# A change to a kernel

A Trainium2 kernel in Tile. Each change is traced through the code before it is run; then its result is given, and at the end why.

## The inputs

From the reference program:

~~~python
D_MODEL = 1024
BATCH = 1
SEQ = 512
DEPTH = 1
DEC_BATCH = 1
DEC_SEQ = 64
PAST_LEN = 256
CHUNK = 64
Q_BLOCK = 128
EPS = 1e-6
SSD_HEADS = 8
SSD_HEAD_DIM = 64
SSD_WIDTH = SSD_HEADS * SSD_HEAD_DIM
SSD_GROUPS = 2
D_STATE = 128
CONV_W = 4
CONV_DIM = SSD_WIDTH + 2 * SSD_GROUPS * D_STATE
MLA_HEADS = 8
QK_NOPE = 64
QK_ROPE = 32
V_HEAD = 64
Q_LORA = 256
KV_LORA = 128
MLA_WIDTH = MLA_HEADS * V_HEAD
ROPE_BASE = 10000.0
MIX_WIDTH = SSD_WIDTH + MLA_WIDTH
S_Z = SSD_WIDTH
S_XBC = S_Z + CONV_DIM
S_DT = S_XBC + SSD_HEADS
S_Q = S_DT + Q_LORA
IN_PROJ = S_Q + KV_LORA + QK_ROPE
D_FF = -(-(8 * D_MODEL) // (3 * 256)) * 256
kernel_name = "hybrid_ssd_mla_streaming_step"
~~~

The reference program's inputs, by name, type and shape:

~~~text
x_prompt: float32 [1, 512, 1024]
x_sample: float32 [1, 64, 1024]
cache_mla_ckv: float32 [1, 1, 256, 128]
cache_mla_krope: float32 [1, 1, 256, 32]
state_ssm: float32 [1, 1, 8, 64, 128]
state_conv: float32 [1, 1, 3, 1024]
w_in: float32 [1, 1024, 1960]
w_uq: float32 [1, 256, 768]
w_uk: float32 [1, 128, 8, 64]
w_uv: float32 [1, 128, 8, 64]
w_out: float32 [1, 1024, 1024]
norm_mix: float32 [1, 1024]
q_norm: float32 [1, 256]
kv_norm: float32 [1, 128]
ssd_norm: float32 [1, 512]
conv_w: float32 [1, 4, 1024]
conv_b: float32 [1, 1024]
dt_bias: float32 [1, 8]
a_log: float32 [1, 8]
d_skip: float32 [1, 8]
norm_ffn: float32 [1, 1024]
w_gate: float32 [1, 1024, 2816]
w_up: float32 [1, 1024, 2816]
w_down: float32 [1, 2816, 1024]
norm_final: float32 [1024]
~~~

## The kernel

This version passes the check below. Parts that the changes do not touch are left out, as marked.

~~~python
from contextlib import ExitStack
import numpy as np
import concourse.bacc as bacc
import concourse.bass as bass
import concourse.tile as tile
from concourse import mybir
from concourse.bass_utils import run_bass_kernel_spmd
from concourse._compat import with_exitstack
F32 = mybir.dt.float32
F32R = mybir.dt.float32r
AF = mybir.ActivationFunctionType
ALU = mybir.AluOpType
AX = mybir.AxisListType.X
PSUM = bass.MemoryType.PSUM
DRAM = bass.MemoryType.DRAM
P = 128
D = 1024
KT = D // P
TP, TS = 512, 64
T = TP + TS
TH = T // 2
PAST = 256
NKEY = T + PAST
H = 8
LQ, LKV = 256, 128
NOPE, ROPE, HD = 64, 32, 64
DFF = 2816
FT = DFF // P
FH = FT // 2
EPS = 1e-6
SCALE = (NOPE + ROPE) ** -0.5
UPW = 3 + TP + 3 + TS
LAST = 18
C_NM, C_NF, C_NL, C_QN, C_KN, C_SN = 0, 8, 16, 24, 26, 27
C_CW, C_CB, C_DS, C_DB, C_AL, C_N = 31, 63, 71, 75, 83, 91
WT_XBC, WT_Z = 0, 8
SM_M = 48
ORDER_CONV = "c3 c6 D c0 c2 U K R c4 c1 c5 c7 Q"
ORDER_SSD = "z0 a4 e4 b4 a0 z2 z1 s4 e0 a1 e1 z3 b0 P g4 s0 a2 g0 b1 s1 v0 v1 e2 a3 e3 g1 p0 b2 q00 k00 k01 q01 p1 k11 s2 b3 s3 g3 g2 k10 q10"
ORDER_ATT = "q11 N S03 y0 y1 y2 S01 S02 S00 S04 S13 y3 T00 X t0 S12 S11 T02 T01 F0 S14 p2 q20 V0 k20 k21 q21 S23 S10 W0 p3 T11 S24 S22 q30 F2 T12 T10 S21 k30 q31 k31 F3 S20 t1 V1 W1 S33 S32 T20 S30 t2 T21 T22 S34 V2 W2 T32 S31 F4 F5 F7 T31 T30 t3 F6 W3 V3"
ORDER_FFN = "O0 O1 Q0 G0 O2 x0 O3 Q1 Q3 O5 x1 Q2 O4 Q4 O6 x2 O7 Q5 x3 Q7 Q6"
@with_exitstack
def hybrid_layer_kernel(ctx: ExitStack, tc: tile.TileContext, a, o):
    nc = tc.nc
    pe, act, dve, pool, sp = nc.tensor, nc.scalar, nc.vector, nc.gpsimd, nc.sync
    def open_pool(name, **kw):
        p = tc.tile_pool(name=name, reuse_waits="tile", **kw)
        return p, p.__enter__()
    def close(p):
        p.__exit__(None, None, None)
    cst = ctx.enter_context(tc.tile_pool(name="cst", bufs=1))
    tpool = ctx.enter_context(tc.tile_pool(name="tpool", bufs=7))
    wpool = ctx.enter_context(tc.tile_pool(name="wpool", bufs=7))
    midp = ctx.enter_context(tc.tile_pool(name="midp", bufs=1))
    cpool = ctx.enter_context(tc.tile_pool(name="cpool", bufs=5))
    a_, apool = open_pool("apool", bufs=4)
    y_, ypool = open_pool("ypool", bufs=4, side="right")
    dpool = ctx.enter_context(tc.tile_pool(name="dpool", bufs=1, space=DRAM))
    psA_, psA = open_pool("psA", bufs=2, space=PSUM)
    def slot(pl, tag, name, **kw):
        return pl.tile([P, 2, T], F32, tag=tag, name=name, **kw)
    def tmp(name, w=T):
        return tpool.tile([P, UPW], F32, tag="t", name=name)[:, :w]
    def halves(ap):
        return ap.rearrange("p (a b) -> p a b", a=2)
    par = cst.tile([P, C_N], F32, name="par")
    act.dma_start(par, a["par"])
    act.preload_act_table_set("natural_log_exp_and_others")
    ident = cst.tile([P, P], F32, name="ident")
    upper = cst.tile([P, P], F32, name="upper")
    ones = cst.tile([P, P], F32, name="ones")
    pool.memset(ones, 1.0)
    epsb = cst.tile([P, 1], F32, name="epsb")
    pool.memset(epsb, EPS)
    nepsb = cst.tile([P, 1], F32, name="nepsb")
    pool.memset(nepsb, -0.5 * EPS)
    def col(c):
        return par[:, c : c + 1]
    wout = [wpool]
    def wslot(wp, name, dt=F32):
        return wp.tile([P, 1024], dt, tag="w", name=name)
    def split_weights(raw, name, wp=None):
        n = raw.shape[1]
        hi, lo = (wslot(wp or wout[0], f"{z}_{name}", F32R)[:, :n] for z in ("wh", "wl"))
        act.copy(hi, raw)
        dve.tensor_tensor(lo, raw, hi.bitcast(F32), ALU.subtract)
        return hi, lo
    def weights(src, n, name):
        raw = wslot(wpool, f"wr_{name}")
        sp.dma_start(raw[:, :n], src)
        return split_weights(raw[:, :n], name)
    def product(ps, terms, n, start=True, stop=True, m=P):
        last = len(terms) - 1
        for k, ((whi, wlo), (xhi, xlo)) in enumerate(terms):
            for i, (w, x) in enumerate(((whi, xhi), (whi, xlo), (wlo, xhi))):
                for hf in range(2):
                    pe.matmul(
                        ps[:m, hf, :n], w, x[:, hf * n : (hf + 1) * n],
                        start=start and k == 0 and i == 0, stop=stop and k == last and i == 2,
                    )
    def wk(w, k, m=P):
        return tuple(z[:, k * m : (k + 1) * m] for z in w)
    def hilo(s):
        r = s.bitcast(F32R)
        return r[:, 0], r[:, 1]
    def split_scaled(s, src, g):
        act.activation(s.bitcast(F32R)[:, 0], src, AF.Copy if g is None else AF.Identity, scale=1.0 if g is None else g)
        if g is None:
            dve.tensor_tensor(s.bitcast(F32R)[:, 1], src, s[:, 0], ALU.subtract)
        else:
            dve.scalar_tensor_tensor(s.bitcast(F32R)[:, 1], src, g, s[:, 0], ALU.mult, ALU.subtract)
    def sum_squares(ssq, src, first):
        if first:
            act.activation(ssq, src, AF.Square)
        else:
            q = tmp("sq", src.shape[1])
            act.activation(q, src, AF.Square)
            dve.tensor_tensor(ssq, ssq, q, ALU.add)
    def mm_tile(name):
        return psA.tile([P, 2, 512], F32, tag="mm", name=name)
    def channel_sums(ssq, ps):
        for hf in range(2):
            pe.matmul(ps[:, hf, :TH], ones, ssq[:, hf * TH : (hf + 1) * TH], start=True, stop=True)
        return ps
    def norm_steps(R, src, n, view=lambda z: z, eps=True):
        w = R.shape[1] if len(R.shape) == 2 else T
        y0, nv, u = (view(tmp(f"nr_{z}", w)) for z in "yvu")
        def first():
            act.activation(y0, src, AF.Ln, scale=1.0 / n, bias=epsb if eps else 0.0)
            dve.tensor_scalar(nv, src, -0.5 / n, -0.5 * EPS if eps else 0.0, ALU.mult, ALU.add)
            act.activation(y0, y0, AF.Exp, scale=-0.5)
            act.activation(u, y0, AF.Square)
        def second():
            dve.tensor_tensor(u, u, nv, ALU.mult)
            dve.scalar_tensor_tensor(R, u, 1.5, y0, ALU.add, ALU.mult)
        return first, second, nv
    def norm_half(R, src, n, view=lambda z: z):
        first, second, nv = norm_steps(R, src, n, view)
        first()
        second()
        return nv
    def norm_factor(R, ps, n):
        norm_half(halves(R), ps[:, :, :TH], n, halves)
    NF = 3
# ... lines 145 to 148 left out
    R1 = cst.tile([P, T], F32, name="R1")
    R1h = halves(R1)
    pss = [psS.tile([P, 2, 512], F32, name=f"ps_first{i}") for i in range(2)] + [mm_tile("ps_first2")]
# ... lines 152 to 154 left out
    xsd, bc, sz = (midp.tile([P, 4, T], F32, tag=z, name=z) for z in ("xsd", "bc", "sz"))
    xrs = []
    for k in range(KT):
# ... lines 158 to 160 left out
        wr = st.tile([P, NF * P], F32, tag="raw", name=f"wr_first{k}", bufs=KT)
        wh = st.tile([P, NF * P], F32R, tag="hi", name=f"wh_first{k}")
        wl = st.tile([P, NF * P], F32R, tag="lo", name=f"wl_first{k}")
# ... lines 164 to 177 left out
    ckv = ckp.tile([P, 2, NKEY], F32R, name="ckv")
    krall = ckp.tile([ROPE, NKEY], F32, name="krall")
    qk_, qkp = open_pool("qkp", bufs=1, side="right")
    qk_bufs = [
        (qkp.tile([100, 2, T], F32, name=f"qs{i}"), qkp.tile([100, 2, NKEY], F32, name=f"ks{i}")) for i in range(2)
# ... lines 183 to 186 left out
        for sign in (1, -1):
# ... lines 188 to 208 left out
    def small_ps(tag, name):
        return psb.tile([P, 512], F32, tag=tag, name=name)
    def norm_ps():
        return psb.tile([P, 2, 512], F32, tag="nm", name="ps_norm", bufs=1)
    def steps(order, **do):
        for z in order.split():
            do[z[0]](*(int(i) for i in z[1:]))
    def in_tile(t, m=P):
        w = weights(a["w_in"][t][:, : KT * m], KT * m, f"in{t}")
        ps = mm_tile(f"ps_in{t}")
        product(ps, [(wk(w, k, m), xs[k]) for k in range(KT)], TH, m=m)
        return ps[:m, :, :TH]
    k1, k2, kr1, kr2, kt, qt0, qt1 = (
        rotp.tile([P, T], F32, name=z) for z in ("k1", "k2", "kr1", "kr2", "kt", "qt0", "qt1")
    )
    wsm = rotp.tile([P, KT, SM_M], F32, name="w_small")
# ... lines 225 to 228 left out
        for hf in range(2):
# ... lines 230 to 233 left out
    for hf in range(2):
        cols = slice(hf * TH, (hf + 1) * TH)
# ... lines 236 to 256 left out
    NCH = 5
    NC8 = NCH * H
    g1 = lambda name, w=NC8: ckp.tile([P, w], F32, name=name)
    ch = lambda z: z.rearrange("p (c h) -> p c h", h=H)
    dt, e, s1, qq, acc = g1("dt"), g1("sp_e"), g1("sp_s"), g1("sp_q"), g1("sp_a")
    ea, dA, cum, ncum = g1("ea", H), g1("dA"), g1("cum"), g1("ncum")
    cumT = ckp.tile([NC8, P], F32, name="cumT")
    cumD = dpool.tile([NC8, P], F32, name="cumD")
    def step_sizes():
        pdt = small_ps("sc", "ps_dt")
# ... lines 267 to 289 left out
    def step_sums():
        pcum = small_ps("sc", "ps_cum")
        pe.matmul(pcum[:, :NC8], upper, dA, start=True, stop=True)
        dve.tensor_copy(cum, pcum[:, :NC8])
        dve.tensor_scalar(ncum, pcum[:, :NC8], -1.0, None, ALU.mult)
    def step_rows():
        pct = small_ps("sc", "ps_cumT")
        pe.transpose(pct[:NC8, :P], cum, ident)
        dve.tensor_copy(cumT, pct[:NC8, :P])
        pool.dma_start(cumD, cumT)
    hcw = cst.tile([P, 40], F32, name="hcw")
    dve.tensor_scalar(hcw, par[:, C_CW : C_CW + 40], 0.5, None, ALU.mult)
    hist = cst.tile([P, 8, 3], F32, name="hist")
    sp.dma_start(hist, a["state_convT"])
    nconv = cst.tile([P, 8, 6], F32, name="nconv")
    def conv_tile(t):
        ps = in_tile(WT_XBC + t)
        up = tmp(f"up{t}", UPW)
# ... lines 308 to 315 left out
        acc = tmp(f"cacc{t}", n)
# ... lines 317 to 319 left out
        th = tmp(f"cth{t}", n)
# ... lines 321 to 324 left out
    def k_rope():
        kr = (kr1, kr2)
        c16, s16 = cs[0:16, 0], cs[0:16, 1]
        for i, (f, g, op) in enumerate(((c16, s16, ALU.subtract), (s16, c16, ALU.add))):
            dve.tensor_tensor(kr[i][0:16], k1[0:16], f, ALU.mult)
            dve.tensor_tensor(kt[0:16], k2[0:16], g, ALU.mult)
            dve.tensor_tensor(kr[i][0:16], kr[i][0:16], kt[0:16], op)
            pool.dma_start(krall[i * 16 : i * 16 + 16, :T], kr[i][0:16])
        pool.dma_start(krall[:, T:], a["cache_kropeT"])
        pool.dma_start(o["kropeT"], krall[:, :T])
# ... lines 335 to 355 left out
    def bank(tag, name):
        return (psq if tag == "sc" else psh).tile([P, 512], F32, tag=tag, name=name, bufs={"sc": 3, "pp": 3, "hm": 2}[tag])
    def product_halves(terms, n, name, evac, hfs=(0, 1)):
        for hf in hfs:
            ps = bank("hm", f"{name}_{hf}")
            cols = slice(hf * n, (hf + 1) * n)
            for k, ((whi, wlo), (xhi, xlo)) in enumerate(terms):
                for i, (w, x) in enumerate(((whi, xhi), (whi, xlo), (wlo, xhi))):
                    pe.matmul(
                        ps[:, :n], w, x[:, cols], start=k == 0 and i == 0, stop=k == len(terms) - 1 and i == 2,
                    )
            evac(ps[:, :n], cols)
    def z_tile(t):
        w = weights(a["w_in"][WT_Z + t], 1024, f"z{t}")
        zh, th = tmp(f"zh{t}"), tmp(f"zt{t}")
        def evac(ps, cols):
            dve.scalar_tensor_tensor(zh[:, cols], ps, 0.5, R1[:, cols], ALU.mult, ALU.mult)
        product_halves([(wk(w, k), xs[k]) for k in range(KT)], TH, f"ps_z{t}", evac)
        act.activation(th, zh, AF.Tanh)
        dve.scalar_tensor_tensor(sz[:, t], th, 1.0, zh, ALU.add, ALU.mult)
    ssd_, sd = open_pool("ssd", bufs=2, side="right")
    hs = sd.tile([P, 512], F32, tag="hT", name="h_s0", bufs=3)
# ... lines 378 to 380 left out
    def chunk_a(c):
        L = P if c < 4 else TS
        t0 = c * P
        tk = slice(t0, t0 + L)
        cb = sd.tile([P, H, P], F32, tag="cumb", name=f"cumb{c}")
        sp.dma_start(cb, cumD[c * H : c * H + H].unsqueeze(0).to_broadcast([P, H, P]))
        el = sd.tile([P, H], F32, tag="el", name=f"el{c}")
        act.activation(el, cb[:, :, L - 1], AF.Exp)
        ecp = sd.tile([P, 4, P], F32, tag="ecp", name=f"ecp{c}")
# ... lines 390 to 395 left out
        xdt = sd.tile([P, 512], F32, tag="xdt", name=f"xdt{c}")
# ... lines 397 to 404 left out
        bt = sd.tile([P, 256], F32, tag="bt", name=f"bt{c}")
        act.copy(bt[:L], pb[:L, :256])
        half[c] = L, tk, cb, ecp, el, xdt, pb, bt
    def chunk_e(c):
        L, tk, cb, ecp, el, xdt, pb, bt = half.pop(c)
# ... lines 410 to 413 left out
        E = sd.tile([P, H, P], F32, tag="E", name=f"E{c}")
# ... lines 415 to 417 left out
        xw = sd.tile([P, 512], F32, tag="xw", name=f"xw{c}")
# ... lines 419 to 429 left out
        L, tk, ecp, el, xdt, bt, xw, wts = pre[c]
        yv = xsd[:, :, tk]
        py = bank("pp", f"ps_y{c}")
# ... lines 433 to 449 left out
    def chunk_s(c):
        L, tk, ecp, el, xdt, bt, xw, wts = pre.pop(c)
# ... lines 452 to 455 left out
        hn = sd.tile([P, 512], F32, tag="hT", name=f"h_{c}", bufs=3)
# ... lines 457 to 468 left out
    def gate(c):
        L = P if c < 4 else TS
        tk = slice(c * P, c * P + L)
        yv = xsd[:, :, tk]
        dve.tensor_tensor(yv, yv, sz[:, :, tk], ALU.mult)
        q = tmp(f"ysq{c}", 4 * L).rearrange("p (t l) -> p t l", t=4)
        act.activation(q, yv, AF.Square)
        ps = bank("pp", f"ps_g{c}")[:, :L]
        for t in range(4):
            pe.matmul(ps, ones, q[:, t], start=t == 0, stop=t == 3)
        act.copy(ssy[:, tk], ps)
    KTILES = [(i * P, P) for i in range(4)] + [(TP, TS), (T, P), (T + P, P)]
# ... lines 481 to 497 left out
        qs, ks = qk_bufs[p % 2]
# ... lines 499 to 504 left out
        def evac_q(ps, cols):
            for j in range(2):
                (dve.tensor_copy if j else act.copy)(qs[0:64, j, cols], ps[64 * j : 64 * j + 64])
        def evac_k(ps, cols):
            for j in range(2):
                act.copy(ks[0:64, j, cols], ps[64 * j : 64 * j + 64])
# ... lines 511 to 515 left out
    def table():
        tc.keep_in_program_order(act.preload_act_table_set("natural_log_exp_and_others"))
# ... lines 518 to 523 left out
    def soft(p, i, scs, nk):
        n = len(scs)
        mx = ap_.tile([P, 2], F32, tag="mx", name="mx", bufs=4)
        sm = ap_.tile([P, 2], F32, tag="sm", name="sm", bufs=4)
        pr = ap_.tile([P, n, nk], F32, tag=f"pr{i}", name=f"pr_{p}_{i}", bufs=2)
# ... lines 529 to 539 left out
        qs, ks = qks[p]
# ... lines 541 to 554 left out
    SBLOCKS = ((0, 0, TS), (1, TS, P), (2, TS + P, P))
    def turn(p, b0):
        bs = ((0,), (1,), (2, 3))[b0]
        w = sum(4 - b for b in bs) * P
        pt = ap_.tile([P, 2, w], F32, tag=f"pt{bs[0]}", name=f"pt{p}_{bs[0]}")
        for j in range(2):
            pp, k = bank("pp", f"ptp{p}_{bs[0]}_{j}"), 0
            for b in bs:
                pts[p, b, j] = pt[:, j, k : k + (4 - b) * P]
                for i in range(b, 4):
                    pe.transpose(pp[:, k : k + P], prs[p, i][:, j, b * P : b * P + P], ident)
                    k += P
            (dve.tensor_copy if j else act.copy)(pt[:, j], pp[:, :w])
    def turn_s(p):
        pt = ap_.tile([P, 3 * P], F32, tag="pts", name=f"pts{p}")
        pp = bank("pp", f"ptp{p}_s")
        for b, k0, kn in SBLOCKS:
            pe.transpose(pp[:kn, b * P : b * P + P], prs[p, 4][:, 0, k0 : k0 + kn], ident)
        act.copy(pt[:TS, :P], pp[:TS, :P])
        dve.tensor_copy(pt[:, P : 3 * P], pp[:, P : 3 * P])
        pts[p, 4] = pt
    def cat(p, pv, q):
        if p not in ocs:
            ocs[p] = slot(cpool, "c", f"cat_o{p}")
        o = ocs[p]
        act.copy(o.bitcast(F32R)[:, 0, q], pv)
        dve.tensor_tensor(o.bitcast(F32R)[:, 1, q], pv, o[:, 0, q], ALU.subtract)
    def values(p):
        pv = bank("pp", f"pv{p}")
        for b in range(4):
            for j in range(2):
                h = 2 * p + j
                pe.matmul(
                    pv[64 * j : 64 * j + 64, b * P :], V[b][:, h * HD : (h + 1) * HD], pts[p, b, j],
                    start=b == 0, stop=True, skip_group_check=b > 0,
                )
        cat(p, pv, slice(0, TP))
    def values_s(p):
        pv = bank("pp", f"pvs{p}")[:, :TS]
        for b, k0, kn in SBLOCKS:
            for j in range(2):
                h = 2 * p + j
                pe.matmul(
                    pv[64 * j : 64 * j + 64], V[4 + b][:kn, h * HD : (h + 1) * HD],
                    pts[p, 4][:kn, b * P + j * TS : b * P + j * TS + TS], start=b == 0, stop=b == 2,
                )
        cat(p, pv, slice(TP, T))
    w_o, begun = {}, set()
    def out_tile(hfs, t):
        terms = []
        for hf in hfs:
            if (hf, t // 2) not in w_o:
                w_o[hf, t // 2] = weights(a["w_out"][hf, t // 2], 1024, f"out{hf}_{t}")
            w = tuple(z[:, t % 2 * 512 : t % 2 * 512 + 512] for z in w_o[hf, t // 2])
            x = cat_y if hf == 0 else [hilo(ocs[k]) for k in range(4)]
            terms += [(wk(w, k), x[k]) for k in range(4)]
        begun.add(t)
        def evac(ps, cols):
            dve.tensor_tensor(x2[t][:, cols], ps, x2[t][:, cols], ALU.add)
        product_halves(terms, TH, f"ps_o{hfs[-1]}_{t}", evac)
    cat_y, x2, x2t = [], [], []
    Ry = tmp("Ry")
    def norm_y():
        for hf in range(2):
            cols = slice(hf * TH, (hf + 1) * TH)
            norm_half(Ry[:, cols], ssy[:, cols], 512)
    def cat_tile(t):
        dve.scalar_tensor_tensor(xsd[:, t], xsd[:, t], col(C_SN + t), Ry, ALU.mult, ALU.mult)
        s = slot(ypool, "a1", f"cat_y{t}")
        split_scaled(s, xsd[:, t], None)
        cat_y.append(hilo(s))
    def load_x2():
        for i2, tag in enumerate(("bc", "sz")):
            z = midp.tile([P, 4, T], F32, tag=tag, name=f"x2_{i2}")
            sp.dma_start(z, a["xT"][:, 4 * i2 : 4 * i2 + 4])
            x2t.append(z)
            x2.extend(z[:, j] for j in range(4))
    ocs = {}
    steps(
        ORDER_ATT, g=gate, N=norm_y, y=cat_tile, X=load_x2, S=scores, T=turn, t=turn_s, V=values, W=values_s,
        F=lambda t: out_tile((0,), t), **pairs,
# ... lines 636 to 640 left out
    w2pool = ctx.enter_context(tc.tile_pool(name="w2pool", bufs=11, reuse_waits="tile"))
    xop = ctx.enter_context(tc.tile_pool(name="xop", bufs=1, reuse_waits="tile"))
    fz = midp.tile([P, 4, T], F32, tag="xsd", name="fz")
# ... lines 644 to 647 left out
    def x_operands(kp):
        last = len(xops) == 3
        if last:
            close(y_)
            pl = ctx.enter_context(tc.tile_pool(name="xop_last", bufs=1, reuse_waits="tile"))
        z = (pl if last else xop).tile([P, 2, 7, TH], F32, name=f"xop{kp}")
# ... lines 654 to 666 left out
    def gu_weights(f):
        r1, r2, s1, s2 = (wslot((w2pool, wpool)[f > 0], f"gu{f}_{z}") for z in range(4))
        sp.dma_start(r2, a["w_gu"][f, :, 1])
        gu_dma.append(sp.dma_start(r1, a["w_gu"][f, :, 0]).ins)
        l, r = (lambda z: z[:, :512]), (lambda z: z[:, 512:])
        dve.tensor_tensor(l(s1), l(r2), r(r2), ALU.add)
        dve.tensor_tensor(l(s2), l(r2), l(r1), ALU.subtract)
        dve.tensor_tensor(r(s1), l(s1), l(r1), ALU.subtract)
        dve.tensor_tensor(r(s2), r(r1), r(s1), ALU.subtract)
        a22 = wslot(w2pool, f"gu{f}_a22", F32R)
        act.copy(l(a22), r(r2))
        out = {"A22": (l(a22), r(a22))}
        for names, w in (("A11", "A12"), r1), (("S1", "S2"), s1), (("S3", "S4"), s2):
            w = split_weights(w, f"gu{f}_{names[0]}", wp=w2pool)
            for i, n in enumerate(names):
                out[n] = tuple(z[:, 512 * i : 512 * i + 512] for z in w)
        dve.tensor_tensor(r(a22), r(r2), l(a22).bitcast(F32), ALU.subtract)
        return out
    w_gu, squared, gu_dma = {}, [], []
    def square(t):
        sum_squares(ss2, x2[t], not squared)
        squared.append(t)
    def prefetch(f):
        w_gu[f] = gu_weights(f)
    def last_out(t):
        hfs = (1,) if t in begun else (0, 1)
        if t == 6:
            with tc.issue_after(gu_dma[0]):
                out_tile(hfs, t)
        else:
            out_tile(hfs, t)
    steps(ORDER_FFN, G=prefetch, O=last_out, Q=square, x=x_operands)
    KPS = tuple(int(z[1]) for z in ORDER_FFN.split() if z[0] == "x")
    PRODUCTS = (("A11", XB11), ("A12", XB21), ("S4", XB22), ("A22", XT4), ("S1", XT1), ("S2", XT2), ("S3", XT3))
    def block_product(ps, w, i, kps=KPS, first=True, last=True, onto=False):
        n, xi = PRODUCTS[i - 1]
        for kp in kps:
            (whi, wlo), x = wk(w[n], kp), xops[kp][:, :, xi]
            for j, (p, q) in enumerate(((whi, x[:, 0]), (whi, x[:, 1]), (wlo, x[:, 0]))):
                pe.matmul(
                    ps, p, q, start=not onto and first and kp == kps[0] and j == 0,
                    stop=onto or (last and kp == kps[-1] and j == 2), skip_group_check=onto,
                )
    def fbank(tag, name):
        return bank(tag, name)[:, :TH]
    prod, Ri = {}, fz[:, 2]
    HC = [slice(hf * TH, (hf + 1) * TH) for hf in range(2)]
    def combine(i, ps, g, u):
        gl, gr, ul, ur = g[:, :TH], g[:, TH:], u[:, :TH], u[:, TH:]
        if i == 1:
            act.copy(gl, ps)
            return
        for out, other in {6: ((ul, gl),), 2: ((gl, gl),), 5: ((ur, ul),), 3: ((gr, ur),), 7: ((ur, ur), (ul, ul)), 4: ((ul, ul),)}[i]:
            dve.tensor_tensor(out, other, ps, ALU.add)
    ORDER = (1, 6, 2, 5, 3, 7, 4)
    def gu_first():
        f, w = 0, w_gu.pop(0)
        g, u = tmp(f"g{f}"), tmp(f"u{f}")
        b = [fbank(tag, f"ps_p0_{i}") for tag, i in zip(("sc", "pp", "sc", "pp", "sc", "pp", "hm"), ORDER)]
        for n, kp in enumerate(KPS[:3]):
            for ps, i in zip(b, ORDER):
                block_product(ps, w, i, [kp], n == 0, False)
        for ps, i in zip(b, ORDER):
            block_product(ps, w, i, KPS[3:], False)
            combine(i, ps, g, u)
        for hf in range(2):
            ps = fbank("hm", "ps_n2")
            pe.matmul(ps, ones, ss2[:, hf * TH : (hf + 1) * TH], start=True, stop=True)
            cols = HC[hf]
            nv = norm_half(R2[:, cols], ps, D)
            act.mul(ss3[:, cols], nv, -2.0 * D * EPS / P)
            dve.scalar_tensor_tensor(Ri[:, cols], nv, -2.0, R2[:, cols], ALU.mult, ALU.mult)
        dve.tensor_tensor(g, g, R2, ALU.mult)
        finish(f, g, u)
    def finish(f, g, u):
        act.activation(g, g, AF.Silu)
        dve.tensor_tensor(u, u, g, ALU.mult)
        s = slot(cpool, "c", f"pr{f}")
        split_scaled(s, u, None)
        prod[f] = hilo(s)
    def gu_steps(f):
        w = w_gu.pop(f) if f in w_gu else gu_weights(f)
        g, u = tmp(f"g{f}"), tmp(f"u{f}")
        gl, gr, ul, ur = g[:, :TH], g[:, TH:], u[:, :TH], u[:, TH:]
        x, y, z = fbank("sc", f"ps_x{f}"), fbank("pp", f"ps_y{f}"), fbank("pp", f"ps_z{f}")
        def m1():
            block_product(x, w, 1)
            act.copy(gl, x)
        def m6():
            block_product(x, w, 6, onto=True)
            act.copy(ul, x)
        def m7():
            block_product(z, w, 7)
            act.copy(ur, z)
        def m2():
            block_product(y, w, 2)
            dve.tensor_tensor(gl, y, gl, ALU.add)
            dve.tensor_tensor(gl, gl, R2[:, :TH], ALU.mult)
        def m5():
            block_product(x, w, 5, onto=True)
            dve.tensor_tensor(ur, x, ur, ALU.add)
        def m4():
            block_product(z, w, 4, onto=True)
            dve.tensor_tensor(ul, z, ul, ALU.add)
        def m3():
            block_product(x, w, 3, onto=True)
            dve.tensor_tensor(gr, x, R2[:, TH:], ALU.mult)
            finish(f, g, u)
        return m1, (m4, m3), (m6, m7, m2, m5)
    wout[0] = w2pool
    def down_terms(fs, t):
        w = weights(a["w_down"][t][:, fs[0] * P : (fs[-1] + 1) * P], len(fs) * P, f"d{fs[0]}_{t}")
        return [(wk(w, k), prod[f]) for k, f in enumerate(fs)]
    def down_half(ps, terms, cols, first=True, last=True):
        for k, ((whi, wlo), (xhi, xlo)) in enumerate(terms):
            for i, (w, x) in enumerate(((whi, xhi), (whi, xlo), (wlo, xhi))):
                pe.matmul(
                    ps, w, x[:, cols], start=first and k == 0 and i == 0, stop=last and k == len(terms) - 1 and i == 2,
                )
    def down(fs):
        for t in range(KT):
            terms = down_terms(fs, t)
            dn = tmp(f"dn{fs[0]}_{t}")
            for hf, cols in enumerate(HC):
                ps = fbank(("hm", "sc", "pp")[(2 * t + hf) % 3], f"ps_d{fs[0]}_{t}")
                down_half(ps, terms, cols)
                if fs[0] == 0:
                    dve.tensor_tensor(x2[t][:, cols], x2[t][:, cols], Ri[:, cols], ALU.mult)
                act.copy(dn[:, cols], ps)
            pool.dma_start(x2[t], dn, accum_op=ALU.add)
    CUTS = (0, 5, 10, 14, LAST, FT)
    PARTS = tuple(range(i, j) for i, j in zip(CUTS, CUTS[1:]))
    gu_first()
    late = ()
    for part in PARTS:
        for f in part:
            if f:
                first, rest, middle = gu_steps(f)
                for step in (first, *late, *middle):
                    step()
                late = rest
            if f == part[0] and f:
                for step in late:
                    step()
                late = ()
                down(prev)
        prev = part
    for step in late:
        step()
    tc.keep_in_program_order(act.preload_act_table_set("natural_log_exp_and_others"))
    NL = len(prev)
    wd = [weights(a["w_dlast"][i], 1024, f"dl{i}") for i in range(NL)]
    def last_terms(t):
        return [(wk(wd[(t * NL + k) // KT], (t * NL + k) % KT), prod[f]) for k, f in enumerate(prev)]
    R3 = R1
    sql = tmp("sq_last")
    parts = [slice(0, 320), slice(320, T)]
    def lbank(tag, name, i):
        return bank(tag, name)[:, : parts[i].stop - parts[i].start]
    def add(t, i, ps):
        y = x2[t][:, parts[i]]
        dve.tensor_tensor(y, ps, y, ALU.add)
    def gain(t, i):
        y = x2[t][:, parts[i]]
        act.activation(y, y, AF.Identity, scale=col(C_NL + t))
    def outs(i, t, r, rp):
        y = x2[t][:, parts[i]]
        if t == KT - 1:
            dve.scalar_tensor_tensor(y, y, col(C_NL + t), r, ALU.mult, ALU.mult)
        elif t in POOLS[i]:
            pool.tensor_tensor(y, y, rp, ALU.mult)
        else:
            dve.tensor_tensor(y, y, r, ALU.mult)
    SENDS = ((2, sp), (3, act), (4, sp), (5, act), (0, sp), (6, act), (7, sp), (1, act))
    def send(i, t, n, q):
        q.dma_start(o["yT"][:, t : t + n, parts[i]], x2t[t // 4][:, t % 4 : t % 4 + n, parts[i]])
    POOLS = ((), (0, 1))
    ORDERS = ((0, 4, 1, 5, 2, 3, 6, 7), (0, 2, 3, 1, 4, 5, 6, 7))
    OUTS = {3: (0, 1), 4: (2, 3), 5: (4,), 6: (5,), 7: (6, 7)}
    ps = [lbank(tag, f"ps_l0_{t}", 0) for t, tag in enumerate(("hm", "hm", "sc", "pp"))]
    for t in range(4):
        down_half(ps[t], last_terms(t)[:-1], parts[0], True, False)
    for t in range(KT):
        if t < 4:
            p = ps[t]
            down_half(p, last_terms(t)[-1:], parts[0], False, True)
        else:
            p = lbank(("hm", "sc", "pp")[t % 3], f"ps_l0_{t}", 0)
            down_half(p, last_terms(t), parts[0])
        add(t, 0, p)
        z = sql[:, parts[0]] if t == 1 else tmp("sq", parts[0].stop)
        act.activation(z, x2[t][:, parts[0]], AF.Square)
        if t < KT - 1:
            gain(t, 0)
        if t in (0, 2, 4):
            pool.tensor_tensor(ss3[:, parts[0]], ss3[:, parts[0]], z, ALU.add)
        elif t == KT - 1:
            for z in (sql[:, parts[0]], z):
# ... lines 865 to 868 left out
    BL = [slice(b, b + P) for b in range(0, W1, P)]
    def token_sums(ps, x, start, stop):
        for b, cols in enumerate(BL):
            pe.matmul(ps[:, b : b + 1], x[:, cols], ones[:, :1], start=start and b == 0, stop=stop and b == len(BL) - 1, skip_group_check=True)
    def done(i, r, rp):
        for k, t in enumerate(ORDERS[i]):
            yield lambda: outs(i, t, r, rp)
    with tc.manual_schedule(engines={pe.engine, dve.engine, pool.engine, act.engine}):
        pn0, pn1 = lbank("sc", "ps_n3_0", 0), bank("pp", "ps_n3_1")[:, : len(BL)]
        first, second, _ = norm_steps(pn0, pn0, D, eps=False)
        q = []
        sent = [set(), set()]
        def out(i, k, r, rp):
            t = ORDERS[i][k]
            outs(i, t, r, rp)
            sent[i].add(t)
            if i == 0 and t ^ 1 in sent[i]:
                send(i, t & 6, 2, sp)
# ... lines 887 to 907 left out
        first, second, _ = norm_steps(Rt, pn1, D, eps=False)
# ... lines 909 to 911 left out
        for _ in range(5):
            pe.matmul(warm[:, :P], ones, ones, start=True, stop=True)
        pr1 = [lbank("sc", f"ps_r3_{z}", 1) for z in range(2)]
        for b, cols in enumerate(BL):
            if b:
                act.mul(diag[:, cols], ident, Rt[:, b : b + 1])
            else:
                dve.tensor_scalar(diag[:, cols], ident, Rt[:, b : b + 1], None, ALU.mult)
        for z in pr1:
            for cols in BL:
                pe.matmul(z[:, cols], ones, diag[:, cols], start=True, stop=True)
        act.copy(R3[:, parts[1]], pr1[1])
        for k in range(KT):
            out(1, k, pr1[0], R3[:, parts[1]])
        for t, q in SENDS:
            send(1, t, 1, q)
    close(psH_)
    close(psQ_)
    issue_in_order(tc, nc)
def _places(text):
    for z in text.split():
        a, _, b = z.partition("-")
        yield from range(int(a), int(b or a) + 1)
def issue_in_order(tc, nc):
    engines = {"PE": nc.tensor, "DVE": nc.vector, "ACT": nc.scalar, "POOL": nc.gpsimd, "SP": nc.sync}
    info = mybir.DependencyInfo(mybir.DependencyClass.NoSync, mybir.DependencyReason.DATA)
    for name, text in ISSUE.items():
        made = [i for i in nc.cur_bb.bb.instructions if i.engine == engines[name].engine]
        order = list(_places(text))
        for a, b in zip(order, order[1:]):
            tc.add_manual_dep(made[b], made[a].name, info, reason="issue order")
ISSUE = {
# ... lines 944 to 957 left out
1342-1343 1348-1355 1344-1347 1322-1341 1356-1511 1572 1512-1559 1575-1576 1560-1571 1577 1596-1598 1578 1573-1574
1593 1584-1585 1579 1581-1583 1602-1604 1623-1625 1594-1595 1614 1586 1605-1606 1590-1592 1611-1613 1632-1634
1587-1589 1608-1610 1607 1580 1599-1601 1620-1622 1641 1626-1628 1647-1648 1629-1631 1649 1642-1643 1615-1616
1635-1637 1617-1619 1638-1640 1653 1656 1658-1667 1644-1646 1650-1652 1654-1655 1668-1669 1657 1682 1694-1705
1683-1693 1670-1681 1730-1741 1706-1729 1742-1748 1754-1766 1749-1751 1778-1789 1767-1777 1752-1753 1790-1824 1850
1825 1862-1873 1838-1847 1851-1852 1886-1887 1853-1861 1826-1828 1848-1849 1829-1831 1898-1902 1832-1837 1874-1885
1888-1892 1903-1909 1893-1897 1910-1939 1946-1957 1940-1945 1958-1993 2018 2030-2041 1994-2005 2093-2094 2019-2029
2006-2017 2095-2099 2054-2065 2042-2053 2078-2090 2066-2068 2091-2092 2100-2107 2069-2076 2123 2077 2108-2122 2124
""",
    "DVE": """
1 0 2-3 48 4-5 7 6 9 12 8 10-11 13-15 17 16 18-20 23 21-22 49 24 58 25 30 26 85 27-29 31-34 67-68 106 36 69 108 37 105
# ... lines 969 to 978 left out
356 353 361 368 377 354 370-371 369 372 375-376 373-374 382 390 378 384 383 385-386 379 389 387 380 397 388 381 393
405 395 391 396 398 394 392 400 399 401 403 402 420 406 404 408 407 409 412 410 417 414 411 413 418 462 416 421 423
419 464 425 422 424 415 433 431 426 432 429 428 427 438 430 434 469 463 436 435 437 439 442 441 443 466 440 444 451
465 446 467-468 452-453 445 447 455 454 448 473 475 456 477 476 474 457 472 470 478 458 449 479 488 459 490 485 492
480 489 491 471 450 503 481 505 493-494 482 460 495 487 500 507 504 496 506 518 461 508 502 510 556 509 512 483 525
511 497 520 519 501 522 486 484 559 521 515 513 517 544 523-524 498 530 537-538 527 541 516 526 499 540 528 514 529
532 547 543 546 549 533 552 539 534 561 550 531 553 563 562 564 535
""",
    "ACT": """
0-5 8 6-7 10 9 13 11 14 12 15 17-18 16 21 19 24 20 23 40 22 25 44 26-27 51 28-33 48-49 55 34-35 37 36 59 50 41-42
# ... lines 989 to 993 left out
208 203 216 233 217 197 204-205 210 213 225 219 232 220 239 206 222 241 223 221 240 228 242-243 224 270 234 229 227
230 237 236 271 231 244 235 247 238 245 248-251 246 256 254 260 253 261 255 258 262 257 264 252 266 265 263 267-268
277 269 259 272-276 283 279-281 284 286 282 278 292 285 290 287 289 288 301 291 293 295 294 297 299 296 300 302-303
298 308 304-305 309 306 311 328 307 310 315-316 312-314 329 317 330 318-319 331 335 320-324 332 336 334 333 325 337
339 338 344-345 342 346 343 326 347-348 353-355 352 351 327 356-357 362 340 363 360 358 341 361 364-366 349 373 376
350 359 379 370 367 369 368 382 385 388 371 391 394
""",
    "POOL": """
0-3 7 18 28 4 8 5 9 6 10 26 11 27 12 29 13-17 20-23 19 24-25 31 30 32-42 53 55 57 59 54 56 58 60 43-52 61-68 101-105
""",
    "SP": """
11-14 16 15 17-20 23 22 25 21 24 31 26 32 39-40 36 33 38 41-42 37 43-47 55 77 62 79 54 56 58 63 81 57 60 59 61 68 66
# ... lines 1006 to 1008 left out
def _tables():
    inv = (1.0 / (10000.0 ** (np.arange(0, ROPE, 2, dtype=np.float32) / np.float32(ROPE)))).astype(np.float32)
    pos = np.concatenate([np.arange(TP), PAST + np.arange(TS)]).astype(np.float32)
    ang = (pos[None, :] * inv[:, None]).astype(np.float32)
    cs = np.stack([np.cos(ang), np.sin(ang)], axis=1).astype(np.float32)
    return np.tile(cs, (H, 1, 1))
def _layout(v):
    c = np.ascontiguousarray
    f = lambda n: np.asarray(v[n])
    ins = {}
    x = np.concatenate([f("x_prompt")[0], f("x_sample")[0]], axis=0)
# ... lines 1020 to 1022 left out
    def tile_k(cols):
        m = cols.shape[1]
        r = np.zeros((P, KT * P), cols.dtype)
        r[:, : KT * m] = cols.reshape(KT, P, m).transpose(1, 0, 2).reshape(P, KT * m)
        return r
    sm = np.zeros((D, SM_M), w.dtype)
    sm[:, 0:16] = w[:, k0 + LKV : k0 + LKV + 16]
    sm[:, 32:48] = w[:, k0 + LKV + 16 : k0 + LKV + 32]
    sm[:, 16:24] = w[:, d0 : d0 + H]
    first = [w[:, k0 : k0 + LKV]] + [w[:, q0 + P * i : q0 + P * i + P] for i in range(2)]
    ins["w_first"] = c(np.concatenate(first, axis=1).reshape(KT, P, 3 * P).transpose(1, 0, 2))
    ins["w_small"] = c(sm.reshape(KT, P, SM_M).transpose(1, 0, 2))
    blocks = [w[:, x0 + P * i : x0 + P * i + P] for i in range(8)]
    blocks += [w[:, z0 + P * i : z0 + P * i + P] for i in range(4)]
    ins["w_in"] = np.stack([tile_k(b) for b in blocks])
    wq = f("w_uq")[0].reshape(2, P, H, NOPE + ROPE)
    wuk = f("w_uk")[0].reshape(LKV, H * NOPE)
# ... lines 1040 to 1047 left out
    ins["w_out"] = c(f("w_out")[0].reshape(2, 4, P, 4, 2, P).transpose(0, 3, 2, 4, 1, 5).reshape(2, 4, P, 1024))
    g = f("w_gate")[0].reshape(KT, P, FT, P).transpose(2, 1, 0, 3)
    u = f("w_up")[0].reshape(KT, P, FT, P).transpose(2, 1, 0, 3)
    eo = lambda z: np.concatenate([z[:, :, 0::2].reshape(FT, P, 512), z[:, :, 1::2].reshape(FT, P, 512)], axis=2)
# ... lines 1052 to 1060 left out
    ins["par"] = c(np.concatenate([
# ... lines 1062 to 1065 left out
        np.tile(f("dt_bias")[0], (P, 1)), np.tile(f("a_log")[0], (P, 1)),
# ... lines 1067 to 1071 left out
_OUTS = {
    "yT": (P, KT, T), "ckvT": (LKV, T), "kropeT": (ROPE, T), "ssm_pT": (P, 512), "ssm_sT": (P, 512), "convT": (P, 8, 6),
}
def kernel(**inputs):
    ins = _layout(inputs)
    nc = bacc.Bacc("TRN2", target_bir_lowering=False, num_devices=1)
    a = {n: nc.dram_tensor(f"in_{n}", z.shape, mybir.dt.from_np(z.dtype), kind="ExternalInput").ap() for n, z in ins.items()}
    o = {n: nc.dram_tensor(f"out_{n}", s, F32, kind="ExternalOutput").ap() for n, s in _OUTS.items()}
# ... lines 1080 to 1092 left out
~~~

## The check

Each version is built for the chip and then run in the instruction-level simulator with its race detector on. The run must end, and the outputs must be finite and agree with the reference within bounds. A version can fail by a data race, a semaphore race, a deadlock, NaN or inf, wrong values, a read of memory that it has not written, or a refusal by the build. The simulator fills memory that was never written with NaN and refuses most reads of bytes that still belong to an earlier tile. Tile gives a tile its slot at its first write; tiles of one tag take their slots in the order in which the code first writes them, while other ready work may be reordered; a deadlock over slots is found when the kernel is built. The race detector takes semaphore waits and drains, with what follows from them, as order. Queue order serves between TensorE's matmuls and transposes, except in the row-tile case below; on another engine it does not order a compute instruction's write after an earlier compute instruction's read, whatever the distance. It also counts as data races, when nothing orders them, two engines on one PSUM bank and 32-partition quadrant, reads included; two matmuls from different row tiles of one tiling mode into one bank and quadrant; and two Pool instructions in which different Q7 cores both read or both write the same 16 partitions, the cores being counted from each operand's start partition. A wait on an engine's compute instruction covers its earlier compute instructions. Most reads of SBUF or PSUM bytes last written under another tensor's name are refused, padding included.

## Change 1, to the kernel above

~~~diff
--- before.py
+++ after.py
@@ -740,10 +740,41 @@
         finish(f, g, u)
     def finish(f, g, u):
         act.activation(g, g, AF.Silu)
+        if f in PAIRED:
+            finish_pair(f, g, u)
+            return
         dve.tensor_tensor(u, u, g, ALU.mult)
         s = slot(cpool, "c", f"pr{f}")
         split_scaled(s, u, None)
         prod[f] = hilo(s)
+    raw_pair, pair_ops, pair_tiles = {}, {}, []
+    def finish_pair(f, g, u):
+        k, second = f // 2, f % 2
+        if not second:
+            raw_pair[k] = slot(cpool, "c", f"up{k}")
+        b = raw_pair[k]
+        dve.tensor_tensor(b[:, second], u, g, ALU.mult)
+        if not second:
+            return
+        if len(pair_tiles) < 2:
+            pair_tiles.append(midp.tile([P, 4, T], F32, tag=("bc", "sz")[len(pair_tiles)], name=f"pair{k}"))
+        z = pair_tiles[(k - 1) % 2].rearrange("p a b -> p (a b)").bitcast(F32R)
+        b = b.rearrange("p a (h n) -> p (a h) n", h=2)
+        d13, d4 = tmp(f"d13_{k}").rearrange("p (a n) -> p a n", a=2), tmp(f"d4_{k}", TH).unsqueeze(1)
+        dve.tensor_tensor(d13, b[:, 0:2], b[:, 1:4:2], ALU.subtract)
+        dve.tensor_tensor(b[:, 1], d13[:, 1], b[:, 0], ALU.subtract)
+        dve.tensor_tensor(d4[:, 0], b[:, 1], b[:, 2], ALU.add)
+        bh, bl = (slot(cpool, "c", f"{n}{k}").bitcast(F32R).rearrange("p a (h n) -> p (a h) n", h=2) for n in ("uph", "upl"))
+        th, tl = (z[:, 3 * TH * i : 3 * TH * i + 3 * TH].rearrange("p (a n) -> p a n", a=3) for i in range(2))
+        ops = {}
+        for raw, hi, lo, names in (
+            (b, bh, bl, ("B11", "T2", "B21", "B22")), (d13, th[:, 0:2], tl[:, 0:2], ("T1", "T3")), (d4, th[:, 2:], tl[:, 2:], ("T4",)),
+        ):
+            act.copy(hi, raw)
+            dve.tensor_tensor(lo, raw, hi.bitcast(F32), ALU.subtract)
+            for i, n in enumerate(names):
+                ops[n] = hi[:, i], lo[:, i]
+        pair_ops[k] = ops
     def gu_steps(f):
         w = w_gu.pop(f) if f in w_gu else gu_weights(f)
         g, u = tmp(f"g{f}"), tmp(f"u{f}")
@@ -774,28 +805,106 @@
             finish(f, g, u)
         return m1, (m4, m3), (m6, m7, m2, m5)
     wout[0] = w2pool
-    def down_terms(fs, t):
-        w = weights(a["w_down"][t][:, fs[0] * P : (fs[-1] + 1) * P], len(fs) * P, f"d{fs[0]}_{t}")
-        return [(wk(w, k), prod[f]) for k, f in enumerate(fs)]
+    acc = [dpool.tile([KT, P, T], F32, name=f"acc{i}") for i in range(2)]
     def down_half(ps, terms, cols, first=True, last=True):
         for k, ((whi, wlo), (xhi, xlo)) in enumerate(terms):
             for i, (w, x) in enumerate(((whi, xhi), (whi, xlo), (wlo, xhi))):
                 pe.matmul(
                     ps, w, x[:, cols], start=first and k == 0 and i == 0, stop=last and k == len(terms) - 1 and i == 2,
                 )
-    def down(fs):
+    def down_plain(fs):
+        n = 1024 // (len(fs) * P)
         for t in range(KT):
-            terms = down_terms(fs, t)
-            dn = tmp(f"dn{fs[0]}_{t}")
+            if t % n == 0:
+                raw = wslot(wpool, f"wr_d{t}")
+                sp.dma_start(
+                    raw.rearrange("p (t c) -> p t c", t=n),
+                    a["w_down"][t : t + n][:, :, fs[0] * P : (fs[-1] + 1) * P].rearrange("t p c -> p t c"),
+                )
+                w = split_weights(raw, f"d{t}")
+            terms = [(wk(w, t % n * len(fs) + k), prod[f]) for k, f in enumerate(fs)]
+            dn = tmp(f"dn{t}")
             for hf, cols in enumerate(HC):
-                ps = fbank(("hm", "sc", "pp")[(2 * t + hf) % 3], f"ps_d{fs[0]}_{t}")
+                ps = fbank(("hm", "sc", "pp")[(2 * t + hf) % 3], f"ps_d{t}")
                 down_half(ps, terms, cols)
-                if fs[0] == 0:
-                    dve.tensor_tensor(x2[t][:, cols], x2[t][:, cols], Ri[:, cols], ALU.mult)
                 act.copy(dn[:, cols], ps)
-            pool.dma_start(x2[t], dn, accum_op=ALU.add)
-    CUTS = (0, 5, 10, 14, LAST, FT)
+            pool.dma_start(acc[1][t], dn)
+            dve.tensor_tensor(x2[t], x2[t], Ri, ALU.mult)
+            pool.dma_start(acc[0][t], x2[t])
+    DOWN = {
+        1: (0, 4, "B11"), 2: (0, 5, "B21"), 3: (1, 6, "B22"), 4: (0, 1, "T4"), 5: (1, 0, "T1"), 6: (1, 4, "T2"), 7: (1, 2, "T3"),
+    }
+    def down_steps(fs, m):
+        ks = [f // 2 for f in fs[::2]]
+        blocks = lambda z: z.rearrange("p (c n) -> p c n", n=P)
+        raw, sums = wslot(wpool, f"wr_d{fs[0]}_{m}"), wslot(wpool, f"ws_d{fs[0]}_{m}")
+        r, q = blocks(raw), blocks(sums)
+        sp.dma_start(
+            raw.rearrange("p (t c) -> p t c", t=2),
+            a["w_down"][2 * m : 2 * m + 2][:, :, fs[0] * P : (fs[-1] + 1) * P].rearrange("t p c -> p t c"),
+        )
+        four = lambda z: z.rearrange("p (a b) n -> p a b n", a=2)
+        dve.tensor_tensor(
+            four(q[:, 0:4]), r[:, 0:4:2].unsqueeze(1).to_broadcast([P, 2, 2, P]), four(r[:, 1:7])[:, :, 0:3:2], ALU.add,
+        )
+        dve.tensor_tensor(q[:, 4:6], q[:, 0:2], r[:, 4:8:2], ALU.add)
+        dve.tensor_tensor(q[:, 6:8], q[:, 4:6], r[:, 5:8:2], ALU.add)
+        w = []
+        for z, b0 in ((r, 1), (q, 0)):
+            hi, lo = (blocks(wslot(w2pool, f"d{fs[0]}_{m}_{len(w)}{i}", F32R)) for i in "hl")
+            act.copy(hi[:, b0:], z[:, b0:])
+            dve.tensor_tensor(lo[:, b0:], z[:, b0:], hi.bitcast(F32)[:, b0:], ALU.subtract)
+            w.append((hi, lo))
+        x, y, z = (fbank(tag, f"ps_d{fs[0]}_{m}") for tag in ("sc", "pp", "hm"))
+        def product_of(i, ps, onto=False):
+            src, b0, name = DOWN[i]
+            hi, lo = w[src]
+            for n, k in enumerate(ks):
+                b = b0 + (n if src else 2 * n)
+                xhi, xlo = pair_ops[k][name]
+                for j, (p, v) in enumerate(((hi[:, b], xhi), (hi[:, b], xlo), (lo[:, b], xhi))):
+                    pe.matmul(
+                        ps, p, v, start=not onto and n == 0 and j == 0, stop=onto or (n == len(ks) - 1 and j == 2),
+                        skip_group_check=onto,
+                    )
+        db, dd = (stage[i][m % 2] for i in range(2))
+        da, dc = (tmp(f"{z}{fs[0]}_{m}") for z in ("da", "dc"))
+        L, R = HC
+        t0, t1 = 2 * m + 1, 2 * m
+        def put(out, ps, sign=1.0):
+            (act.copy(out, ps) if sign > 0 else act.mul(out, ps, sign))
+        def send(i, out, src):
+            pool.dma_start(out, src, accum_op=ALU.add)
+        def m1():
+            product_of(1, x)
+            put(dd, x)
+            send(0, acc[0][t0][:, L], dd)
+        def m6():
+            product_of(6, x, True)
+            put(db[:, L], x, -1.0)
+        def m7():
+            product_of(7, z)
+            put(dc[:, R], z)
+        def m2():
+            product_of(2, y)
+            put(da[:, L], y)
+        def m5():
+            product_of(5, x, True)
+            put(db[:, R], x, -1.0)
+            send(0, acc[0][t1], db)
+        def m4():
+            product_of(4, z, True)
+            put(dc[:, L], z)
+            send(1, acc[1][t1], dc)
+        def m3():
+            product_of(3, x, True)
+            put(da[:, R], x)
+            send(1, acc[1][t0], da)
+        return m1, (m4, m3), (m6, m7, m2, m5)
+    CUTS = (0, 2, 6, 10, 14, LAST, FT)
+    PAIRED = range(2, LAST)
     PARTS = tuple(range(i, j) for i, j in zip(CUTS, CUTS[1:]))
+    stage = []
     gu_first()
     late = ()
     for part in PARTS:
@@ -806,14 +915,31 @@
                     step()
                 late = rest
             if f == part[0] and f:
-                for step in late:
-                    step()
-                late = ()
-                down(prev)
+                if prev[0] in PAIRED:
+                    if not stage:
+                        stage.extend(((fz[:, 0], fz[:, 2]), (fz[:, 3, :TH], fz[:, 3, TH:])))
+                    for m in range(KT // 2):
+                        first, rest, middle = down_steps(prev, m)
+                        for step in (first, *late, *middle):
+                            step()
+                        late = rest
+                else:
+                    for step in late:
+                        step()
+                    late = ()
+                    down_plain(prev)
         prev = part
     for step in late:
         step()
     tc.keep_in_program_order(act.preload_act_table_set("natural_log_exp_and_others"))
+    x2.clear()
+    for i2, tag in enumerate(("bc", "sz")):
+        x2t[i2] = z = midp.tile([P, 4, T], F32, tag=tag, name=f"sum_{i2}")
+        rows = lambda i, n: acc[i][n].rearrange("t p c -> p t c")
+        sp.dma_start(z, rows(0, slice(4 * i2, 4 * i2 + 4)))
+        for j in (0, 2):
+            pool.dma_start(z[:, j : j + 2], rows(1, slice(4 * i2 + j, 4 * i2 + j + 2)), accum_op=ALU.add)
+        x2.extend(z[:, j] for j in range(4))
     NL = len(prev)
     wd = [weights(a["w_dlast"][i], 1024, f"dl{i}") for i in range(NL)]
     def last_terms(t):
@@ -958,11 +1084,7 @@
 1342-1343 1348-1355 1344-1347 1322-1341 1356-1511 1572 1512-1559 1575-1576 1560-1571 1577 1596-1598 1578 1573-1574
 1593 1584-1585 1579 1581-1583 1602-1604 1623-1625 1594-1595 1614 1586 1605-1606 1590-1592 1611-1613 1632-1634
 1587-1589 1608-1610 1607 1580 1599-1601 1620-1622 1641 1626-1628 1647-1648 1629-1631 1649 1642-1643 1615-1616
-1635-1637 1617-1619 1638-1640 1653 1656 1658-1667 1644-1646 1650-1652 1654-1655 1668-1669 1657 1682 1694-1705
-1683-1693 1670-1681 1730-1741 1706-1729 1742-1748 1754-1766 1749-1751 1778-1789 1767-1777 1752-1753 1790-1824 1850
-1825 1862-1873 1838-1847 1851-1852 1886-1887 1853-1861 1826-1828 1848-1849 1829-1831 1898-1902 1832-1837 1874-1885
-1888-1892 1903-1909 1893-1897 1910-1939 1946-1957 1940-1945 1958-1993 2018 2030-2041 1994-2005 2093-2094 2019-2029
-2006-2017 2095-2099 2054-2065 2042-2053 2078-2090 2066-2068 2091-2092 2100-2107 2069-2076 2123 2077 2108-2122 2124
+1635-1637 1617-1619 1638-1640 1653 1656 1644-1646 1650-1652 1654-1655 1657
 """,
     "DVE": """
 1 0 2-3 48 4-5 7 6 9 12 8 10-11 13-15 17 16 18-20 23 21-22 49 24 58 25 30 26 85 27-29 31-34 67-68 106 36 69 108 37 105
@@ -979,10 +1101,7 @@
 356 353 361 368 377 354 370-371 369 372 375-376 373-374 382 390 378 384 383 385-386 379 389 387 380 397 388 381 393
 405 395 391 396 398 394 392 400 399 401 403 402 420 406 404 408 407 409 412 410 417 414 411 413 418 462 416 421 423
 419 464 425 422 424 415 433 431 426 432 429 428 427 438 430 434 469 463 436 435 437 439 442 441 443 466 440 444 451
-465 446 467-468 452-453 445 447 455 454 448 473 475 456 477 476 474 457 472 470 478 458 449 479 488 459 490 485 492
-480 489 491 471 450 503 481 505 493-494 482 460 495 487 500 507 504 496 506 518 461 508 502 510 556 509 512 483 525
-511 497 520 519 501 522 486 484 559 521 515 513 517 544 523-524 498 530 537-538 527 541 516 526 499 540 528 514 529
-532 547 543 546 549 533 552 539 534 561 550 531 553 563 562 564 535
+465 446 467-468 452-453 445 447 455 454 448 456-458 449 459 450 460-461
 """,
     "ACT": """
 0-5 8 6-7 10 9 13 11 14 12 15 17-18 16 21 19 24 20 23 40 22 25 44 26-27 51 28-33 48-49 55 34-35 37 36 59 50 41-42
@@ -994,12 +1113,10 @@
 208 203 216 233 217 197 204-205 210 213 225 219 232 220 239 206 222 241 223 221 240 228 242-243 224 270 234 229 227
 230 237 236 271 231 244 235 247 238 245 248-251 246 256 254 260 253 261 255 258 262 257 264 252 266 265 263 267-268
 277 269 259 272-276 283 279-281 284 286 282 278 292 285 290 287 289 288 301 291 293 295 294 297 299 296 300 302-303
-298 308 304-305 309 306 311 328 307 310 315-316 312-314 329 317 330 318-319 331 335 320-324 332 336 334 333 325 337
-339 338 344-345 342 346 343 326 347-348 353-355 352 351 327 356-357 362 340 363 360 358 341 361 364-366 349 373 376
-350 359 379 370 367 369 368 382 385 388 371 391 394
+298 308 304-305 309 306 311 328 307 310 315-316 312-314 329 317 330 318-319 331 320-327
 """,
     "POOL": """
-0-3 7 18 28 4 8 5 9 6 10 26 11 27 12 29 13-17 20-23 19 24-25 31 30 32-42 53 55 57 59 54 56 58 60 43-52 61-68 101-105
+0-3 7 18 28 4 8 5 9 6 10 26 11 27 12 29 13-17 20-23 19 24-25 31 30 32-42 53 55 57 59 54 56 58 60 43-52 61-68
 """,
     "SP": """
 11-14 16 15 17-20 23 22 25 21 24 31 26 32 39-40 36 33 38 41-42 37 43-47 55 77 62 79 54 56 58 63 81 57 60 59 61 68 66
~~~

### Trace

**Step 1. Hunks in order.**
- `finish` / `finish_pair`: for f in `PAIRED`, products go to `up{k}` (cpool tag "c", bufs 5). Split operands go to `uph`/`upl` in cpool and to `pair_tiles` in midp tags "bc"/"sz". Temporaries `d13` and `d4` come from tpool.
- `down_plain` replaces `down` for the first part. New DRAM tiles `acc[0]`, `acc[1]` are [8,128,576].
- `down_steps`: seven products, banks "sc", "pp", "hm", two wpool slots, four w2pool slots, stage regions in `fz`, accumulating DMAs to DRAM.
- `CUTS`, `PAIRED`, `stage`, and the driver loop.
- Final reload of `x2` from `acc`.
- `ISSUE` tails cut for PE, DVE, ACT and POOL.

**Step 2. Operand algebra.** `b.rearrange("p a (h n) -> p (a h) n", h=2)` gives b0=B11, b1=B12, b2=B21, b3=B22. `b[:, 0:2]` minus `b[:, 1:4:2]` gives (B11-B12, B12-B22), which is (-T1, -T3) in Winograd's form. `b[:,1] = d13[1] - b0` is B12-B22-B11 = -T2. `d4 = b1 + b2` is B21-T2 = -T4. B12 is overwritten only after `d13` has read it, and both are DVE instructions on a tracked tile. No product names B12.

**Step 3. Weight sums.** `raw` holds r0..r3 (output 2m, four f) and r4..r7 (output 2m+1). With A11=r4, A12=r5, A21=r0, A22=r1 for n=0, and plus 2 for n=1:
- `four(r[:, 1:7])` has rows [1,2,3],[4,5,6], and `0:3:2` picks 1,3 and 4,6.
- q0,q1 = A21+A22; q2,q3 = A21+A11; q4,q5 = A21+A22+A11; q6,q7 = that plus A12.

This is Winograd with the first row negated: S1=q0, S2=q4, S3=-q2, S4=-q6. `DOWN` indexes: product 1 uses 4+2n, 2 uses 5+2n, 4 uses 1+2n, 3 uses 6+n, 5 uses 0+n, 6 uses 4+n, 7 uses 2+n. All agree. Block r0 is not split (`b0` = 1) and never used as an operand.

**Step 4. Do the sums come out?** In primed form M1'..M6' are the negatives of the kernel's m1..m6, and M7' = +m7.
- x after m1+m6 is -U2; `put(db[:, L], x, -1.0)` gives U2.
- x after m5 is -U4; db[:,R] = U4.
- x after m3 is -C12' = +C12; da[:,R] holds C12.
- da[:,L]=m2 and dd=m1 give C11.
- z=m7 goes to dc[:,R]: U4+M7' = C22. z+m4 goes to dc[:,L]: U2+M7'-M4' = C21.

Rows: t0=2m+1 for da, dd; t1=2m for db, dc. Left and right halves match too. For the first trip m=0 the outputs are 1 and 0, for m=3 they are 7 and 6. `ks` for fs=(2,3,4,5) is [1,2], for (14..17) [7,8]. The values are right.

**Step 5. PSUM flags.** m1 starts with start=True at n=0, j=0; m6, m5, m3 use `onto` (start False), so each column's written bit stays set and they add. Each bank tile holds a single group, so no other start clears it. A read of x by ACT sits between products, each of which ends with stop=True, and Tile orders same-bank pairs of two engines; the Trainium skill's PSUM page says that hardware allows a synchronised read in mid-group.

**Step 6. PSUM slots.** Worst "hm": the late z of step m-1 plus the new z = 2 of 2. "sc": late x plus new x = 2 of 3. "pp": f=6's late z plus down's y = 2; f=7's y and z = 2, with down's z in "hm". `down_plain` runs after `late` is emptied. It fits.

**Step 7. Is cpool short (5)?** At f=2: pr0, pr1, up1. Then uph1, upl1: five, with pr0 and pr1 free after `down_plain`, already issued. up2 and uph2 take those, and upl2 takes up1's slot. At down of (2..5), f=6's `finish` writes up3: live uph1, upl1, uph2, upl2, up3 = 5, since up2 is dead. uph3 is written at finish(7), which comes when f=8 is reached, after the last late `m3` of down. For f=18, pr18 is the fifth likewise; pr19 comes at f=20. No cycle.

**Step 8. w2pool (11) and wpool (7).** At f=7 the four tiles of down m=3 are still needed by late m4, m3, and `gu_weights(7)` makes 1+6=7: 11 of 11. At down m=0, f=6 keeps a22 and the S3/S4 pair, 3, plus 4 = 7; for m=1, 4+4 = 8. Earlier releases depend only on already issued PE work. wpool tiles are read only by the splits and sums beside them, so they free at once.

**Step 9. tpool (7).** Peak is g,u of two f plus `d13`, `d4` = 6. In down: late da, dc plus new da, dc = 4. After down: da, dc, g7, u7. Enough.

**Step 10. midp reuse.** pair1 in "bc" is first written at finish(3), reached at f=4. The last readers of `x2_0`, the DVE multiply by `Ri` and the DMA to `acc[0]`, were issued at f=2. th, tl take 2*864 = 1728 of 2304 columns, written before reading. Pair 3 overwrites tile 0 after down's last T4 use. `sum_0` and `sum_1` come after everything.

**Step 11. `fz` stages.** `fz[:, 2]` is `Ri`, dead after `down_plain`. `fz[:, 0]` and `fz[:, 3]`: `R2` and `ss3` live on, and `ss2` dies in `gu_first`. Their definitions fall in lines left out, so whether `ss3` or `R2` overlaps row 0 or 3 cannot be read here. If one did, the values would be wrong. No printed line shows an overlap.

**Step 12. DRAM.** `acc[1][t]` is written whole with dn and `acc[0][t]` with x2*Ri before any accumulate. Each later accumulate hits a tile of a tracked pool. The DMA page says that an accumulating DMA beside another on the same bytes must wait for the earlier semaphore, and that is the write-after-write wait that Tile makes. The accumulates are issued from Pool, the legal engine for them. Residual is counted once. The reload adds acc[1] onto acc[0] and updates `x2t`, which the final `send` uses.

**Step 13. `down_plain`.** n=1024/256=4; index t%4*2+k runs 0..7, and weights are reloaded at t=0 and 4. prod[0] and prod[1] exist. The rebound name `acc` comes after `step_sizes` has run.

**Step 14. Operands.** The DVE broadcast sum has three free dims, all SBUF, partition 0. F32R outputs are written by ACT and DVE as in `split_weights`. N=288 fits a bank.

**Step 15. Issue tables.** PE stops at 1657, and 1658-1669 is a run of 12, the size of gu_steps(1)'s m1, so the kept part ends in `gu_first`. ACT 317-327 counts as 1+8+2 of `gu_first`, and 328-331 are the four copies of `gu_weights(1)`. DVE likewise ends at 461, with 462-469 for the eight of `gu_weights(1)`. All precede the first changed instruction. The end of the SP table is left out.

**Step 16. Weighing.** The algebra, slots and bank counts close on printed lines. The riskiest new access is the write of the stages into `fz[:, 0]` and `fz[:, 3]`. `Ri`'s row is closed by `down_plain`, the others rest on unseen definitions. The 11-of-11 use of w2pool is closed by down's last four tiles being released by steps issued before any later weights. The forecast is that the version should pass, with wrong values through `fz` as the leading alternative.

Verdict before the run: it passes the check (chance of passing: 75 in 100).

### Result

The version passed the check.

## Why change 1 passed

A near version deadlocked:

~~~text
DeadlockException: Deadlock detected!
Tile gu4_1_3841 (needed by I-3844, InstDMACopy from kernel.py::669) is waiting for a slot of tag 'w' of pool 'wpool' (bufs=7); all of that tag's slots are held by gu2_1_3417, gu3_0_3744, gu3_1_3745, gu3_2_3746, gu3_3_3747, wr_d0_3572, wr_d4_3658.
If the tiles on a line above must be live at the same time, raise bufs= for their tag or give some of them another tag.
  line 1200, in kernel: with tile.TileContext(nc, schedule_with_timeline_sim=True) as tc:
~~~

From that version to this one:

~~~diff
--- before.py
+++ after.py
@@ -1085,6 +1085,5 @@
 1593 1584-1585 1579 1581-1583 1602-1604 1623-1625 1594-1595 1614 1586 1605-1606 1590-1592 1611-1613 1632-1634
 1587-1589 1608-1610 1607 1580 1599-1601 1620-1622 1641 1626-1628 1647-1648 1629-1631 1649 1642-1643 1615-1616
-1635-1637 1617-1619 1638-1640 1653 1656 1658-1667 1644-1646 1650-1652 1654-1655 1668-1669 1657 1682 1694-1705
-1683-1693 1670-1681 1730-1741 1706-1729 1742-1748 1754-1766 1749-1751 1778-1789 1767-1777 1752-1753 1790-1825
+1635-1637 1617-1619 1638-1640 1653 1656 1644-1646 1650-1652 1654-1655 1657
 """,
     "DVE": """
@@ -1103,6 +1102,5 @@
 405 395 391 396 398 394 392 400 399 401 403 402 420 406 404 408 407 409 412 410 417 414 411 413 418 462 416 421 423
 419 464 425 422 424 415 433 431 426 432 429 428 427 438 430 434 469 463 436 435 437 439 442 441 443 466 440 444 451
-465 446 467-468 452-453 445 447 455 454 448 473 475 456 477 476 474 457 472 470 478 458 449 479 488 459 490 485 480
-489 491 471 450 481-482 460 487 461 483 486 484
+465 446 467-468 452-453 445 447 455 454 448 456-458 449 459 450 460-461
 """,
     "ACT": """
@@ -1116,6 +1114,5 @@
 230 237 236 271 231 244 235 247 238 245 248-251 246 256 254 260 253 261 255 258 262 257 264 252 266 265 263 267-268
 277 269 259 272-276 283 279-281 284 286 282 278 292 285 290 287 289 288 301 291 293 295 294 297 299 296 300 302-303
-298 308 304-305 309 306 311 328 307 310 315-316 312-314 329 317 330 318-319 331 335 320-324 332 336 334 333 325 337
-339 338 342-343 326-327 340-341
+298 308 304-305 309 306 311 328 307 310 315-316 312-314 329 317 330 318-319 331 320-327
 """,
     "POOL": """
~~~

`issue_in_order` takes its numbers as places in `made`, the instructions of one engine in program order. Change 1 alters that order after f=2, so a number left over from the old program names another instruction.

Recounted for DVE: `gu_first` ends at 461, `gu_weights(1)` is 462-469, f=1's `m2` and `m5` are 470-472, and `gu_weights(2)` is 473-480. f=1's late steps are 481-484, f=2's `m2` is 485-486 and its `m5` 487. Its late `m4` is 488, `m3` is 489, and `finish_pair`'s product is 490. The first split of `down_plain` is 491.

The near version's DVE tail reads `490 485 480 489 491`. Place 490 needs `g` after `Silu`, which needs 485 and 486, yet 485 is pinned behind 490. That cycle also holds 480, the last reader of `gu2_1`, and 491, the reader of `wr_d0`. The message lists both as held. It does not name the pair, so the pair is likely. In the kernel before the change, 488-495 were `gu_weights(3)`, issued before f=2's late steps, so the tail was sound there.

This version ends the DVE table with `450 460-461`, inside `gu_first`, whose places have not moved. The deciding rule comes from the code.

On a chip. No chip run of this version is shown, and a pass in the simulator leaves that open.

The trace in hindsight. The forecast was right. Step 15 decided it: the DVE table ends at 461, PE at 1657 (7*12+2 = 86 matmuls, 1572-1657), and ACT keeps 317-327 and 328-331, all before the first changed instruction. Recounts agree: cpool 5 of 5, w2pool 4+7 = 11 of 11, and 1728 of 2304 columns. Step 11 rested on left-out lines for `R2`, `ss2` and `ss3`. The pass settles for the simulator that the stages in `fz` overwrite nothing needed. Step 16 called those stages the riskiest access, while the near version broke at the tables.

To carry over. When a change inserts or moves instructions in a kernel whose issue order is pinned by position, recount where each engine's program first differs. Check that every table ends before that place, or that no kept entry puts an instruction ahead of one that it depends on, whether for its data or for the pool slot that the other frees.
